# A change to a kernel

A Trainium2 kernel in raw Bass. Each change is traced through the code before it is run; then its result is given, and at the end why.

## The inputs

From the reference program:

~~~python
D_MODEL = 1024
BATCH = 1
SEQ = 256
DEPTH = 2
DEC_BATCH = 1
DEC_SEQ = 1024
PAST_LEN = 256
GRID_W = 64
HEAD_DIM = 64
A_HEADS = 8
A_KV_HEADS = 2
A_GROUP = A_HEADS // A_KV_HEADS
A_WIDTH = A_HEADS * HEAD_DIM
B_HEADS = 4
B_QK_DIM = 32
B_V_DIM = 64
B_WIDTH = B_HEADS * B_V_DIM
C_HEADS = 4
C_DK = 32
C_DV = 64
C_WIDTH = C_HEADS * C_DV
GATE_RANK = 16
GLA_TAU = 16.0
CHUNK = 64
D_MIX = A_WIDTH + B_WIDTH + C_WIDTH
Q_BLOCK = 128
ROPE_THETA = 10000.0
EPS = 1e-6
IN_SIZES = (A_WIDTH, A_KV_HEADS * HEAD_DIM, A_KV_HEADS * HEAD_DIM,
            B_HEADS * 2 * B_QK_DIM, B_HEADS * 2 * B_QK_DIM, B_WIDTH,
            C_HEADS * C_DK, C_HEADS * C_DK, C_WIDTH, 2 * GATE_RANK, D_MIX)
IN_WIDTH = sum(IN_SIZES)
kernel_name = 'hybrid_diffusion_parallel_heads_step'
~~~

The reference program's inputs, by name, type and shape:

~~~text
x_prompt: float32 [1, 256, 1024]
x_sample: float32 [1, 1024, 1024]
c: float32 [1, 1024]
cache_a_k: float32 [1, 2, 2, 256, 64]
cache_a_v: float32 [1, 2, 2, 256, 64]
cache_b_k: float32 [1, 2, 4, 256, 64]
cache_b_v: float32 [1, 2, 4, 256, 64]
state_c_fwd: float32 [1, 2, 4, 32, 64]
state_c_bwd: float32 [1, 2, 4, 32, 64]
c_ctx: float32 [1024]
w_mod: float32 [2, 1024, 3072]
b_mod: float32 [2, 3072]
g_pre: float32 [2, 1024]
g_post: float32 [2, 1024]
w_in: float32 [2, 1024, 3104]
w_out: float32 [2, 1024, 1024]
a_q_gain: float32 [2, 64]
a_k_gain: float32 [2, 64]
b_lambda_q1: float32 [2, 32]
b_lambda_k1: float32 [2, 32]
b_lambda_q2: float32 [2, 32]
b_lambda_k2: float32 [2, 32]
b_out_gain: float32 [2, 64]
c_gate_w_fwd: float32 [2, 16, 128]
c_gate_b_fwd: float32 [2, 128]
c_gate_w_bwd: float32 [2, 16, 128]
c_gate_b_bwd: float32 [2, 128]
c_out_gain: float32 [2, 64]
~~~

## The kernel

This version passes the check below. Parts that the changes do not touch are left out, as marked.

~~~python
from contextlib import ExitStack
import concourse.bass as bass
from concourse import mybir
F32 = mybir.dt.float32
F32R = mybir.dt.float32r
ACT = mybir.ActivationFunctionType
ALU = mybir.AluOpType
AX_X = mybir.AxisListType.X
P = 128
D_MODEL = 1024
DEPTH = 2
SEQ, DEC_SEQ, PAST = 256, 1024, 256
# ... lines 13 to 15 left out
B_HEADS, B_QK, B_V = 4, 32, 64
C_HEADS, C_DK, C_DV = 4, 32, 64
RANK, TAU = 16, 16.0
EPS = 1e-6
ROPE_THETA = 10000.0
KD = D_MODEL // P
TS = DEC_SEQ // P
TP = SEQ // P
T = TS + TP
TOK = T * P
NB = 512
# ... lines 27 to 30 left out
IN_WIDTH = U_COL0 + D_MODEL
BLOCKS = [("z", 2 * NB, NB), ("z", 0, NB), ("z", NB, NB), ("c", C_COL0, NB),
          ("u", U_COL0, NB), ("u", U_COL0 + NB, NB), ("lr", LR_COL0, P)]
Z_BLOCKS = 3
RING = 12
# ... lines 36 to 45 left out
class ProjectionFront:
    def __init__(self, nc, ctx, l, io, per, s):
        self.l, self.io, self.per, self.s = l, io, per, s
        self.stage = ctx.enter_context(nc.sbuf_tensor("w_stage", [P, STAGES, NB], F32))
        self.xs = ctx.enter_context(nc.sbuf_tensor("x_tiles", [P, 2, D_MODEL], F32))
        self.xn = ctx.enter_context(nc.sbuf_tensor("x_normed", [P, D_MODEL], F32))
        self.ss = ctx.enter_context(nc.sbuf_tensor("x_stats", [P, 3, T], F32))
        self.tp = [ctx.enter_context(nc.psum_tensor(f"h_tr{i}", [P, KD, P], F32)) for i in range(2)]
    def load_x(self, sp, t):
        s, io = self.s, self.io
        if t >= 2:
            sp.wait_ge(s["p_xn"], t - 1)
        new, old, r = ((io["y_sample"], io["x_sample"], t * P) if t < TS
                       else (io["y_prompt"], io["x_prompt"], (t - TS) * P))
        with sp.If(self.l < 1):
            sp.dma_start(self.xs[:, t % 2, :], old[r:r + P, :]).then_inc(s[f"p_x{t % 2}"], 16)
        with sp.Else():
            sp.dma_start(self.xs[:, t % 2, :], new[r:r + P, :]).then_inc(s[f"p_x{t % 2}"], 16)
    def load_w(self, sp, first, end):
        s = self.s
        for n in range(first, min(end, KD * len(BLOCKS))):
            (_, c0, cols), k = BLOCKS[n // KD], n % KD
            if n >= STAGES:
                sp.wait_ge(s["p_wlo"], n - STAGES + 1)
            sp.dma_start(self.stage[:, n % STAGES, 0:cols],
                         self.io["w_in"][bass.ds(self.l, 1), k * P:(k + 1) * P, c0:c0 + cols].rearrange("a p n -> (a p) n")
                         ).then_inc(s[f"p_w{n % STAGES}"], 16)
    def square(self, act, t):
        s, ss = self.s, self.ss
        act.wait_ge(s[f"p_x{t % 2}"], 16 * (t // 2 + 1))
        if t:
            act.wait_ge(s["p_turned"], t)
        act.activation(self.xn[:, :], self.xs[:, t % 2, :], ACT.Square, accum_out=ss[:, 0, t:t + 1]).then_inc(s["p_sq"], 1)
        act.wait_ge(s["p_sq"], t + 1)
        act.activation(ss[:, 1, t:t + 1], ss[:, 0, t:t + 1], ACT.Sqrt, bias=self.per["eps"][:, :],
                       scale=1.0 / D_MODEL).then_inc(s["p_std"], 1)
    def norm_x(self, dve, t):
        s, ss = self.s, self.ss
        dve.wait_ge(s["p_std"], t + 1)
        dve.reciprocal(ss[:, 2, t:t + 1], ss[:, 1, t:t + 1]).then_inc(s["p_rstd"], 1)
        dve.wait_ge(s["p_rstd"], t + 1)
        dve.tensor_scalar(self.xn[:, :], self.xs[:, t % 2, :], ss[:, 2, t:t + 1], None, ALU.mult).then_inc(s["p_xn"], 1)
    def turn(self, pe, t):
        s = self.s
        pe.wait_ge(s["p_xn"], t + 1)
        if t >= 2:
            pe.wait_ge(s["p_h32"], t - 1)
        for k in range(KD):
            mm = pe.transpose(self.tp[t % 2][:, k, :], self.xn[:, k * P:(k + 1) * P], self.per["ident"][:, :])
# ... lines 95 to 138 stand in the diff
            for i, name in enumerate(("b_lambda_q1", "b_lambda_k1", "b_lambda_q2", "b_lambda_k2")):
                sp.dma_start(lams[:, i, :], layer(io[name]).broadcast_to([P, B_QK])).then_inc(s["m_small"], 16)
            for i, name in enumerate(("a_q_gain", "a_k_gain", "b_out_gain", "c_out_gain")):
                sp.dma_start(per["gains"][:, i, :], layer(io[name]).broadcast_to([P, HEAD_DIM])).then_inc(s["m_small"], 16)
            for r in range(2):
                sp.dma_start(per["b_gain"][r * B_V:(r + 1) * B_V, :], layer(io["b_out_gain"]).rearrange("a d -> d a")).then_inc(s["m_small"], 16)
            sp.dma_start(lam_c[:, :], layer(io["lam_consts"]).broadcast_to([P, 2])).then_inc(s["m_small"], 16)
            C = C_HEADS * C_DK
            gw = per["gate_w"]
            sp.dma_start(gw[0:RANK, 0:C], layer(io["c_gate_w_fwd"]).rearrange("a r c -> (a r) c")).then_inc(s["m_small"], 16)
# ... lines 149 to 247 stand in the diff
            return ctx.enter_context(nc.sbuf_tensor(name, shape, dt))
        h_hi = sb("h_hi", [P, KD, TOK], F32R)
        h_lo = sb("h_lo", [P, KD, TOK], F32R)
        w_hi = sb("w_hi", [P, RING, NB], F32R)
        w_lo = sb("w_lo", [P, RING, NB], F32R)
        stage, tp = f.stage, f.tp
        h32 = sb("h32", [P, KD, P])
        zt = sb("z_raw", [P, 3, NB])
        zo = sb("z_out", [P, 3, NB])
        tm = sb("z_tmp", [P, 3, NB])
        hst = sb("head_stats", [P, 2, 3, A_HEADS])
        zp = [ctx.enter_context(nc.psum_tensor(f"z_acc{i}", [P, NB], F32)) for i in range(4)]
        block = ctx.enter_context(nc.Block())
        Zs, Us = io["Zs"], io["Us"]
        NW = KD * len(BLOCKS)
        def group(t):
            return 0 if t < TS else 1
        uses = []
        for b, (kind, _, _) in enumerate(BLOCKS):
# ... lines 267 to 274 left out
        first_use = {b: min(i for i, u in enumerate(uses) if u[0] == b) for b in range(len(BLOCKS))}
        last_use = {b: max(i for i, u in enumerate(uses) if u[0] == b) for b in range(len(BLOCKS))}
# ... lines 277 to 289 left out
        def _(sp):
            def store_z(b, t):
                i = b * T + t
                sp.wait_ge(s["p_zo"], i + 1)
                c0 = BLOCKS[b][1]
                sp.dma_start(Zs[tile_rows(t), c0:c0 + NB], zo[:, i % 3, :]).then_inc(s[f"p_out{i % 3}"], 16)
                if t >= TS:
                    rows = slice((t - TS) * P, (t - TS + 1) * P)
                    outs = {0: (), NB: (("new_a_k", 0, A_KV), ("new_a_v", A_KV * HEAD_DIM, A_KV)),
                            2 * NB: (("new_b_k", 0, B_HEADS), ("new_b_v", B_HEADS * B_V, B_HEADS))}[c0]
                    for name, c, heads in outs:
                        dst = io[name][bass.ds(l, 1), :, rows, :].rearrange("a h t d -> t (a h) d")
# ... lines 302 to 310 left out
            f.load_x(sp, 2)
            f.load_w(sp, STAGES, KD)
            f.load_x(sp, 3)
            for b, (kind, _, _) in enumerate(BLOCKS):
                for t in range(T):
                    if b == 0 and t + 4 < T:
                        f.load_x(sp, t + 4)
                    if t == 0:
                        f.load_w(sp, (b + 1) * KD, (b + 1) * KD + (KD if b else STAGES))
                    elif b == 0 and t == T - 4:
                        f.load_w(sp, KD + STAGES, 2 * KD)
# ... lines 322 to 331 left out
        def _(pe):
            def product(i, acc, lhs, rhs, b, w_first):
# ... lines 334 to 336 left out
                for k in range(KD):
# ... lines 338 to 341 left out
                    parts = ((h_hi, w_hi), (h_hi, w_lo), (h_lo, w_hi))
                    for q, (hh, ww) in enumerate(parts):
                        w_ap, h_ap = ww[:, slot, rhs if not w_first else lhs], hh[:, k, lhs if not w_first else rhs]
                        mm = pe.matmul(acc, w_ap if w_first else h_ap, h_ap if w_first else w_ap,
                                       start=(k == 0 and q == 0), stop=(k == KD - 1 and q == 2))
                        if last and q == 2 and k < KD - 1:
                            mm.then_inc(s["p_wfree"], 1)
                mm.then_inc(s["p_acc"], 1)
            f.turn(pe, 1)
            for i, (b, what, j) in enumerate(uses):
                acc = zp[i % 4]
                if b == 0:
                    pe.wait_ge(s["p_h"], j + 1)
                if what == "z":
                    product(i, acc[:, :], tile_rows(j), slice(0, NB), b, False)
                elif what == "cv":
                    product(i, acc[:, 0:2 * P], tile_rows(j), slice(2 * P, 4 * P), b, False)
                else:
                    m = 0 if what == "lr" else int(what[-1])
                    tb = tok_block(j)
                    product(i, acc[:, 0:tb.stop - tb.start], slice(m * P, (m + 1) * P), tb, b, True)
                if b == 0 and j + 2 < T:
                    f.turn(pe, j + 2)
        @block.scalar
        def _(act):
            def hi_h(t):
                act.wait_ge(s["p_h32"], t + 1)
                act.copy(h_hi[:, :, tile_rows(t)], h32[:, :, :]).then_inc(s["p_hhi"], 1)
            def hi_w(n):
                cols = BLOCKS[n // KD][2]
# ... lines 372 to 374 left out
                act.copy(w_hi[:, n % RING, 0:cols], stage[:, n % STAGES, 0:cols]).then_inc(s["p_whi"], 1)
            def evacuate(i):
                b, what, j = uses[i]
                act.wait_ge(s["p_acc"], i + 1)
                acc = zp[i % 4]
                if what == "z":
                    if i >= 3:
                        act.wait_ge(s["p_zo"], i - 2)
                    if BLOCKS[b][1] <= NB:
# ... lines 384 to 386 left out
                        act.activation(tm[:, 0, 0:w], acc[:, 0:w], ACT.Square)
                    act.copy(zt[:, i % 3, :], acc[:, :]).then_inc(s["p_ev"], 1)
                elif what[0] == "u":
# ... lines 390 to 392 left out
                    act.activation(zo[:, q % 3, 0:n], acc[:, 0:n], ACT.Silu).then_inc(s["p_ev"], 1)
                elif what == "cv":
                    act.copy(per["cv"][:, j, :], acc[:, 0:2 * P]).then_inc(s["p_ev"], 1)
                else:
                    tb = tok_block(j)
                    rows = 2 * RANK if what == "lr" else P
                    dst = per["lrT"] if what == "lr" else per["cqT"] if what == "cT0" else per["ckT"]
                    act.copy(dst[0:rows, tb], acc[0:rows, 0:tb.stop - tb.start]).then_inc(s["p_ev"], 1)
            def head_std(i):
# ... lines 402 to 406 left out
                act.activation(hst[:, i % 2, 1, 0:heads], hst[:, i % 2, 0, 0:heads], ACT.Sqrt, bias=per["eps"][:, :],
# ... lines 408 to 431 left out
        def _(pool):
            for n in range(NW):
                cols = BLOCKS[n // KD][2]
                pool.wait_ge(s["p_whi"], n + 1)
                pool.tensor_tensor(w_lo[:, n % RING, 0:cols], stage[:, n % STAGES, 0:cols],
                                   w_hi[:, n % RING, 0:cols].bitcast(F32), ALU.subtract).then_inc(s["p_wlo"], 1)
        @block.vector
        def _(dve):
# ... lines 440 to 446 left out
                    ins = dve.tensor_scalar(h32[:, k, :], tp[t % 2][:, k, :], per["h_scale"][:, g, k:k + 1],
                                            per["h_shift"][:, g, k:k + 1], ALU.mult, ALU.add)
                ins.then_inc(s["p_h32"], 1)
            def lo_h(t):
                dve.wait_ge(s["p_hhi"], t + 1)
                dve.tensor_tensor(h_lo[:, :, tile_rows(t)], h32[:, :, :], h_hi[:, :, tile_rows(t)].bitcast(F32),
                                  ALU.subtract).then_inc(s["p_h"], 1)
# ... lines 454 to 469 left out
            def head_sums(i):
                c0 = BLOCKS[i // T][1]
# ... lines 472 to 476 left out
                dve.tensor_reduce(hst[:, i % 2, 0, 0:heads], heads_view(tm[:, 0, 0:w], heads), AX_X,
                                  ALU.add).then_inc(s["p_hss"], 1)
            def finish_tile(i):
                b, t = divmod(i, T)
                c0 = BLOCKS[b][1]
# ... lines 482 to 530 left out
CHUNK = 64
NC_S, NC_P = DEC_SEQ // CHUNK, SEQ // CHUNK
S_SLOTS = NC_S + 1 + NC_P + 1
def gla_block(nc, l, io, per, mid, att, s):
    CD, CV = C_HEADS * C_DK, C_HEADS * C_DV
    with ExitStack() as ctx:
        def sb(name, shape, dt=F32):
            return ctx.enter_context(nc.sbuf_tensor(name, shape, dt))
        def ps(name):
            return ctx.enter_context(nc.psum_tensor(name, [P, NB], F32))
# ... lines 541 to 552 left out
        post = sb("post_by_row", [2 * KD, P])
# ... lines 554 to 567 left out
        def _(sp):
# ... lines 569 to 571 left out
            for d, name in enumerate(("state_c_fwd", "state_c_bwd")):
                for h in range(C_HEADS):
                    sp.dma_start(st[h * C_DK:(h + 1) * C_DK, d, 0, h * C_DV:(h + 1) * C_DV],
                                 io[name][bass.ds(l, 1), h, :, :].rearrange("a x y -> (a x) y")).then_inc(s["g_st0"], 16)
            sp.wait_ge(s["g_post"], 1)
            sp.dma_start(io["Gs"].rearrange("g (k p) -> (g k) p", p=P), post[:, :]).then_inc(s["g_stored"], 16)
# ... lines 578 to 586 left out
        def _(pe):
            pe.transpose(tr_ps[0:2 * KD, 0:P], per["post"][:, :, :].rearrange("p g k -> p (g k)"), per["ident"][:, :]).then_inc(s["g_postT"], 1)
            for i in range(T // 2):
                if i >= 2:
                    pe.wait_ge(s["g_min"], i - 1)
                for t in (2 * i, 2 * i + 1):
                    mm = pe.matmul(cum_ps[i % 2][:, (t % 2) * 2 * CD:(t % 2 + 1) * 2 * CD], per["lrT"][:, tile_rows(t)],
                                   per["gate_w"][:, :], start=True, stop=True)
                mm.then_inc(s["g_pre"], 1)
            pe.wait_ge(s["g_gate"], 1)
            def running_sums(t):
# ... lines 598 to 601 left out
                for d in range(2):
                    mm = pe.matmul(cum_ps[t % 2][:, d * P:(d + 1) * P], gate[:, t, d * CD:(d + 1) * CD], per["tri"][:, d, :],
                                   start=True, stop=True)
                mm.then_inc(s["g_cum"], 1)
            running_sums(0)
            running_sums(1)
            for t in range(T):
                b = t % 2
                pe.wait_ge(s["g_mul"], t + 1)
                if t == 0:
                    pe.wait_ge(s["g_post"], 1)
                if t:
                    pe.wait_ge(s["g_k2t"], t)
                for d in range(2):
                    mm = pe.transpose(tr_ps[:, d * P:(d + 1) * P], kt[:, b, 1, d, :], per["ident"][:, :])
# ... lines 617 to 629 left out
                for c in range(2):
                    rows = slice(c * CHUNK, (c + 1) * CHUNK)
                    for d in range(2):
                        mm = pe.matmul(ds_ps[c][:, d * CV:(d + 1) * CV], k2t[rows, b, d, :], per["cv"][rows, t, :],
# ... lines 634 to 638 left out
                for h in range(C_HEADS):
                    cols = slice(h * C_DV, (h + 1) * C_DV)
                    for d in range(2):
                        mm = pe.matmul(o_ps[:, cols], am[:, b, d, h, :], per["cv"][:, t, cols], start=(d == 0), stop=(d == 1))
                mm.then_inc(s["g_o"], 1)
            for n, t in enumerate(backward):
# ... lines 645 to 649 left out
                for c in range(2):
                    for d in range(2):
                        mm = pe.matmul(cum_ps[n % 2][c * CHUNK:(c + 1) * CHUNK, 0:CV], qt[:, t, d, c * CHUNK:(c + 1) * CHUNK],
# ... lines 653 to 671 left out
        def _(act):
# ... lines 673 to 684 left out
            def exps(t):
# ... lines 686 to 695 left out
                for d in range(2):
                    for c in range(2):
                        cols = slice(c * CHUNK, (c + 1) * CHUNK)
# ... lines 699 to 713 left out
        def _(dve):
# ... lines 715 to 730 left out
            def both(ap):
                return ap.unsqueeze(1).broadcast_to([P, 2, P])
# ... lines 733 to 786 left out
KT_S = (PAST + DEC_SEQ) // P
# ... lines 788 to 795 left out
PREP_Q, PREP_MAX, PREP_LAST = 3, 6, 27
# ... lines 797 to 804 left out
def attention_front(nc, ctx):
    def sb(name, shape, dt=F32):
        return ctx.enter_context(nc.sbuf_tensor(name, shape, dt))
# ... lines 808 to 823 left out
    src = io["Zs"][:, bass.ds(c, w)].rearrange("(t p) d -> p t d", p=P)
    first = 0 if what == "q" else PAST // P
# ... lines 826 to 829 left out
        c0 = (h % 2) * B_QK if (u == "B" and what == "k") else 0
        src = cache[bass.ds(l, 1), bass.ds(head, 1), :, bass.ds(c0, w)].rearrange("a b (t p) d -> p (a b t) d", p=P)
# ... lines 832 to 839 left out
    def do(ins):
        n[0] += 1
        ins.then_inc(s["a_pool"], 1)
        pool.wait_ge(s["a_pool"], chain0 + n[0])
    def copy(dst, src):
        one = per["one"][:, :].unsqueeze(2).broadcast_to(list(src.shape))
        return pool.tensor_tensor(dst, src, one, ALU.mult)
# ... lines 847 to 869 left out
def attention_block(nc, l, io, per, mid, att, s):
    A, B = "A", "B"
    KR = {A: P, B: 3 * B_QK + 2}
    SCALE = {A: float(HEAD_DIM) ** -0.5, B: float(B_QK) ** -0.5}
    with ExitStack() as ctx:
        def sb(name, shape, dt=F32):
            return ctx.enter_context(nc.sbuf_tensor(name, shape, dt))
# ... lines 877 to 882 left out
        acc = sb("prob_sums", [P, 2, DEC_SEQ])
# ... lines 884 to 890 left out
        ob = ctx.enter_context(nc.psum_tensor("att_out", [P, NB], F32))
# ... lines 892 to 961 left out
        def _(pe):
            def prep(p, i):
# ... lines 964 to 971 left out
                if i < PREP_Q:
                    for j in range(4):
                        mm = pe.matmul(bank[:, j * P:(j + 1) * P], kst[u][:, 4 * i + j, :], per["ident_r"][:, :],
                                       start=True, stop=True)
                elif i < PREP_MAX or i >= PREP_LAST:
                    g = i - (PREP_Q if i < PREP_MAX else PREP_LAST)
                    src = qst2 if u == A and i >= PREP_LAST else qst[u]
                    for t in range(4 * g, min(4 * g + 4, T)):
                        mm = pe.matmul(bank[:, (t - 4 * g) * P:(t - 4 * g + 1) * P], src[:, t, :], per["ident_r"][:, :],
                                       start=True, stop=True)
                else:
                    m, rows = i - PREP_MAX, P if u == A else 3 * B_QK
                    if m < 2 * TS:
                        parts = [(m // 2, (m % 2) * NB, NB)]
                    else:
                        q0 = 2 * (m - 2 * TS)
                        keys0 = 2 * NB if q0 < TS else KT_S * P
                        parts = [(q0, keys0, SEQ), (q0 + 1, keys0, SEQ)]
                    for x, (t, k0, n) in enumerate(parts):
                        mm = pe.matmul(bank[:, x * SEQ:x * SEQ + n], qT[u][0:rows, tile_rows(t)], kT[u][0:rows, k0:k0 + n],
                                       start=True, stop=True)
                mm.then_inc(s["a_work"], 1)
            def scores(p, i, c):
# ... lines 995 to 1002 left out
                if j is not None:
                    parts = [(tile_rows(j), slice(c * NB, (c + 1) * NB), bank[:, :])]
                else:
                    parts = [(tile_rows(KT_S + k), slice(DEC_SEQ, TOK), bank[:, k * SEQ:(k + 1) * SEQ]) for k in range(2)]
                for keys, q, out in parts:
                    if u == A:
                        pe.matmul(out, kT[u][:, keys], qT[u][:, q], start=True, stop=False)
                        mm = pe.matmul(out, kT2[:, keys], qT2[u][:, q], start=False, stop=True)
                    else:
                        mm = pe.matmul(out, kT[u][:, keys], qT2[u][:, q], start=True, stop=True)
                mm.then_inc(s["a_scores"], 1)
            def weigh(p, i):
# ... lines 1015 to 1022 left out
                if j is not None:
                    for rows, q in halves(NB):
                        mm = pe.matmul(ob[rows, :], v[u][:, j, :], probs[:, q], start=(j == 0), stop=(j == KT_S - 1))
                    mm.then_inc(s["a_pv"], 1)
                else:
                    bank = work_bank(pe, prompt_use(p))
                    for what in range(2):
                        for k in range(2):
                            for rows, q in halves(P):
                                lhs = per["ones"][:, :] if what else v[u][:, KT_S + k, :]
                                mm = pe.matmul(bank[rows, what * P:(what + 1) * P], lhs,
                                               probs[:, k * SEQ + q.start:k * SEQ + q.stop], start=(k == 0), stop=(k == 1))
                    mm.then_inc(s["a_pv"], 1)
            def sums(p):
                bank = work_bank(pe, sums_use(p))
                for j in range(summed(p), KT_S):
                    last = pr[:, (p * STEPS + TILE_AT.index(j)) % NPB, :]
                    for rows, q in halves(NB):
                        pe.matmul(bank[rows, :], per["ones"][:, :], last[:, q], start=(j == summed(p)), stop=False)
                pe.wait_ge(s["a_add"], adds(p, LAST))
                for rows, q in halves(NB):
                    mm = pe.matmul(bank[rows, :], per["ones"][:, :], acc[:, p % 2, q], start=False, stop=True)
                mm.then_inc(s["a_sum"], 1)
# ... lines 1046 to 1080 left out
        def _(act):
            def stand(p, i):
# ... lines 1083 to 1085 left out
                if i < PREP_Q:
                    cols = slice(i * NB, (i + 1) * NB)
# ... lines 1088 to 1090 left out
                else:
                    g = i - (PREP_Q if i < PREP_MAX else PREP_LAST)
                    cols = slice(g * NB, min((g + 1) * NB, TOK))
# ... lines 1094 to 1111 left out
            def split_hi(u, h):
# ... lines 1113 to 1122 left out
                act.copy(qs[:, :, 0:w], q[:, :, :]).then_inc(s[f"a_hi{u}"], 1)
# ... lines 1124 to 1147 left out
        def _(dve):
            def maxima(p):
                u, h = of_unit(p)
                for i in range(PREP_MAX, PREP_LAST):
# ... lines 1152 to 1156 left out
                    if m < 2 * TS:
                        dst, src = nmx[:, m // 2, m % 2:m % 2 + 1], bank[:, :]
                    else:
                        q0 = 2 * (m - 2 * TS)
                        dst = nmx[:, q0:q0 + 2, 2] if q0 < TS else nm[:, TS:T]
                        src = bank[:, :].rearrange("p (t n) -> p t n", t=2)
                    dve.tensor_reduce(dst, src, AX_X, ALU.max, negate=True).then_inc(s["a_wkdve"], 1)
                wait_read(dve, prep_use(p, PREP_LAST - 1))
                dve.tensor_reduce(nm[:, 0:TS], nmx[:, 0:TS, :], AX_X, ALU.min).then_inc(s["a_own"], 1)
# ... lines 1166 to 1169 left out
                dve.tensor_tensor(mc[:, :, 1], nm[:, :], mc[:, :, 0].bitcast(F32), ALU.subtract).then_inc(s["a_nm"], 1)
            def weighted(p, o, r, first, n):
                u, h = of_unit(p)
                for c, (rows, _) in enumerate(halves(n)):
                    cols = slice(first + c * n, first + (c + 1) * n)
# ... lines 1175 to 1182 left out
                            ins = dve.scalar_tensor_tensor(out=dst, in0=o[rows, 0:n], scalar=per["neg_lam"][rows, 0:1],
                                                           in1=r[rows, 0:n], op0=ALU.mult, op1=ALU.mult)
# ... lines 1185 to 1232 left out
def output_block(nc, l, io, per, mid, s):
    KA, KB, KC = 4, 2, 2
    with ExitStack() as ctx:
        def sb(name, shape, dt=F32):
            return ctx.enter_context(nc.sbuf_tensor(name, shape, dt))
        w_hi = sb("wo_hi", [P, KD, D_MODEL], F32R)
        w_lo = sb("wo_lo", [P, KD, D_MODEL], F32R)
        gp = sb("post_rows", [P, 2, D_MODEL])
        su, wst = output_front(per)
# ... lines 1242 to 1249 left out
        m_hi = sb("mT_hi", [P, 2, KD, P], F32R)
        m_lo = sb("mT_lo", [P, 2, KD, P], F32R)
        tp = [ctx.enter_context(nc.psum_tensor(f"c_tr{i}", [P, KC, P], F32)) for i in range(2)]
        bs = [ctx.enter_context(nc.psum_tensor(f"b_sums{i}", [P, KB, P], F32)) for i in range(2)]
        yp = [ctx.enter_context(nc.psum_tensor(f"y_acc{i}", [P, D_MODEL], F32)) for i in range(2)]
# ... lines 1255 to 1263 left out
        def lo_part(eng, k):
            eng.wait_ge(s["o_whi"], k + 1)
            eng.tensor_tensor(w_lo[:, k, :], wst[k % 4][:, 0:D_MODEL], w_hi[:, k, :].bitcast(F32),
                              ALU.subtract).then_inc(s["o_wlo_dve" if k in BY_VECTOR else "o_wlo"], 1)
        @block.sync
        def _(sp):
# ... lines 1270 to 1272 left out
            def load_x(t):
                if t >= 2:
                    sp.wait_ge(s["o_y"], t - 1)
                new, old, r = ((io["y_sample"], io["x_sample"], t * P) if t < TS
                               else (io["y_prompt"], io["x_prompt"], (t - TS) * P))
                with sp.If(l < 1):
                    sp.dma_start(xt[:, t % 2, :], old[r:r + P, :]).then_inc(s[f"o_x{t % 2}"], 16)
                with sp.Else():
                    sp.dma_start(xt[:, t % 2, :], new[r:r + P, :]).then_inc(s[f"o_x{t % 2}"], 16)
# ... lines 1282 to 1285 left out
            for k in range(2, KD):
# ... lines 1287 to 1289 left out
                if k == 3:
                    load_x(0)
                    load_x(1)
            sp.wait_ge(s["g_stored"], 16)
            for g in range(2):
                sp.dma_start(gp[:, g, :], io["Gs"][g:g + 1, :].broadcast_to([P, D_MODEL])).then_inc(s["o_gp"], 16)
            next_su(2)
            for t in range(T):
                if t + 3 < T:
                    next_su(t + 3)
                if t + 2 < T:
                    load_x(t + 2)
# ... lines 1302 to 1305 left out
        def _(pe):
            def turn(t):
                if t >= 2:
                    pe.wait_ge(s["o_mix"], t - 1)
                for k in range(KC):
                    mm = pe.transpose(tp[t % 2][:, k, :], mid["oc"][:, t, k * P:(k + 1) * P], per["ident"][:, :])
                mm.then_inc(s["o_turned"], 1)
                pe.wait_ge(s["o_bsq"], t + 1)
                if t >= 2:
                    pe.wait_ge(s["o_bstd"], t - 1)
                pe.matmul(bs[t % 2][:, :, :].rearrange("p k t -> p (k t)"), per["pair_ones"][:, :],
                          bsq[:, :, :].rearrange("p k t -> p (k t)"), start=True, stop=True).then_inc(s["o_bss"], 1)
            turn(0)
            turn(1)
            turn(2)
            for t in range(T):
# ... lines 1322 to 1324 left out
                for c in range(2):
                    cols = slice(c * NB, (c + 1) * NB)
                    for k in range(KD):
                        if t == 0 and c == 0:
                            wait_lo(pe, k)
                        for q, (mm_, ww) in enumerate(((m_hi, w_hi), (m_hi, w_lo), (m_lo, w_hi))):
                            mm = pe.matmul(yp[t % 2][:, cols], mm_[:, t % 2, k, :], ww[:, k, cols],
                                           start=(k == 0 and q == 0), stop=(k == KD - 1 and q == 2))
                mm.then_inc(s["o_acc"], 1)
                if t + 3 < T:
                    turn(t + 3)
        @block.scalar
        def _(act):
            def b_std(t):
# ... lines 1339 to 1341 left out
                act.activation(bst[:, t % 2, :, :], bs[t % 2][:, :, :], ACT.Sqrt, bias=per["eps"][:, :],
                               scale=1.0 / B_V).then_inc(s["o_bstd"], 1)
            def hi(t):
                act.wait_ge(s["o_mix"], t + 1)
                if t >= 2:
                    act.wait_ge(s["o_acc"], t - 1)
                act.copy(m_hi[:, t % 2, :, :], mx[:, :, :]).then_inc(s["o_mhi"], 1)
            def w_split(k):
                act.wait_ge(s[f"o_w{k % 4}"], 16 * (k // 4 + 1))
                act.copy(w_hi[:, k, :], wst[k % 4][:, 0:D_MODEL]).then_inc(s["o_whi"], 1)
# ... lines 1352 to 1357 left out
            hi(0)
# ... lines 1359 to 1362 left out
            hi(1)
            for t in range(T):
# ... lines 1365 to 1371 left out
                act.activation(yst[:, 1, t:t + 1], yst[:, 0, t:t + 1], ACT.Sqrt, bias=per["eps"][:, :],
                               scale=1.0 / D_MODEL).then_inc(s["o_std"], 1)
                if t + 2 < T:
                    hi(t + 2)
# ... lines 1376 to 1381 left out
        def _(dve):
            do = Chain(dve, s["o_dve"])
            def b_diff(t):
# ... lines 1385 to 1387 left out
                do(dve.tensor_tensor(bd[:, t % 2, :, :], o[:, 0, :, tile_rows(t)], o[:, 1, :, tile_rows(t)], ALU.add))
                dve.tensor_tensor(bsq[:, :, :], bd[:, t % 2, :, :], bd[:, t % 2, :, :], ALU.mult).then_inc(s["o_bsq"], 1)
            def mix(t):
# ... lines 1391 to 1393 left out
                dve.scalar_tensor_tensor(out=bd[:, b, :, :], in0=bd[:, b, :, :], scalar=per["b_gain"][:, 0:1], in1=bst[:, b, :, :],
                                         op0=ALU.mult, op1=ALU.mult).then_inc(s["o_bn"], 1)
# ... lines 1396 to 1400 left out
                dve.tensor_tensor(mx[:, 0:KA, :], mid["oa"][:, :, tile_rows(t)], su[:, b, 0:KA, :], ALU.mult)
                dve.tensor_tensor(mx[:, KA:KA + KB, :], bd[:, b, :, :], su[:, b, KA:KA + KB, :], ALU.mult)
                dve.tensor_tensor(mx[:, KA + KB:, :], tp[b][:, :, :], su[:, b, KA + KB:, :], ALU.mult).then_inc(s["o_mix"], 1)
            def lo(t):
                dve.wait_ge(s["o_mhi"], t + 1)
                dve.tensor_tensor(m_lo[:, t % 2, :, :], mx[:, :, :], m_hi[:, t % 2, :, :].bitcast(F32),
                                  ALU.subtract).then_inc(s["o_mlo"], 1)
            def finish(t):
# ... lines 1409 to 1412 left out
                dve.scalar_tensor_tensor(out=yt[:, b, :], in0=yp[b][:, :], scalar=yst[:, 2, t:t + 1], in1=gp[:, g, :],
                                         op0=ALU.mult, op1=ALU.mult).then_inc(s["o_y1"], 1)
                dve.wait_ge(s["o_y1"], t + 1)
                dve.wait_ge(s[f"o_x{b}"], 16 * (t // 2 + 1))
                dve.tensor_tensor(yt[:, b, :], yt[:, b, :], xt[:, b, :], ALU.add).then_inc(s["o_y"], 1)
# ... lines 1418 to 1433 left out
def prologue_block(nc, io, per, s):
    with ExitStack() as ctx:
        crow = ctx.enter_context(nc.sbuf_tensor("cond_rows", [2 * KD, P], F32))
        tr = ctx.enter_context(nc.psum_tensor("cond_tr", [P, NB], F32))
        block = ctx.enter_context(nc.Block())
        loads = [(per["ident"][:, :], io["ident"]), (crow[0:KD, :], io["c"].rearrange("b (k p) -> (b k) p", p=P)),
                 (crow[KD:, :], io["c_ctx"].rearrange("(k p) -> k p", p=P)),
                 (per["tri"][:, :, :], io["tri"]), (per["bdmask"][:, :], io["bdmask"]),
                 (per["cosA"][:, :, :], io["ropeA"][0].rearrange("(t p) d -> p t d", p=P)),
                 (per["sinA"][:, :, :], io["ropeA"][1].rearrange("(t p) d -> p t d", p=P)),
                 (per["cosB"][:, :, :], io["ropeB"][0].rearrange("(t p) d -> p t d", p=P)),
                 (per["sinB"][:, :, :], io["ropeB"][1].rearrange("(t p) d -> p t d", p=P))]
        @block.sync
        def _(sp):
            for dst, src in loads:
                sp.dma_start(dst, src).then_inc(s["c_load"], 16)
        @block.vector
        def _(dve):
            dve.memset(per["eps"][:, :], EPS).then_inc(s["c_set"], 1)
            dve.memset(per["gate_w"][:, :], 0.0).then_inc(s["c_set"], 1)
            dve.memset(per["lrT"][2 * RANK:2 * RANK + 1, :], 1.0).then_inc(s["c_set"], 1)
            dve.memset(per["one"][:, :], 1.0).then_inc(s["c_set"], 1)
            dve.memset(per["ones"][:, :], 1.0).then_inc(s["c_set"], 1)
# ... lines 1457 to 1466 stand in the diff
            pe.transpose(tr[:, 0:2 * KD], crow[:, :], per["ident"][0:2 * KD, 0:2 * KD]).then_inc(s["c_tr"], 1)
        @block.scalar
        def _(act):
            act.wait_ge(s["c_tr"], 1)
            act.activation(per["cond"][:, :, :].rearrange("p k g -> p g k"), tr[:, 0:2 * KD].rearrange("p (g k) -> p g k", g=2),
# ... lines 1472 to 1478 stand in the diff
           "g_at", "g_dsm", "g_ds", "g_oi", "g_o", "g_oc", "g_inter", "g_act", "g_abs", "g_sx", "g_ln", "g_css", "g_cstd", "g_dve", "g_norm", "g_qbd", "g_qt", "g_bwd"]
        + ["a_ones", "a_rawA", "a_rawB", "a_vA", "a_vB", "a_splitA", "a_splitB", "a_pv", "a_pool", "a_work", "a_wkdve", "a_wkact",
           "a_nm", "a_exp", "a_scores", "a_out", "a_own", "a_rs", "a_hiA", "a_hiB", "a_add", "a_sum"]
        + ["o_mix", "o_su0", "o_su1", "o_y", "o_x0", "o_x1", "o_st0", "o_st1", "o_wlo", "o_wlo_dve", "o_w0", "o_w1", "o_w2", "o_w3", "o_gp", "o_mlo",
           "o_turned", "o_y1", "o_acc", "o_bsq", "o_bn", "o_bss", "o_bstd", "o_mhi", "o_whi", "o_sq", "o_std", "o_dve"]
        + [f"p_w{i}" for i in range(STAGES)] + [f"p_out{i}" for i in range(3)] + [f"p_new{i}" for i in range(3)])
def program(nc, io):
    with ExitStack() as ctx:
        def sb(name, shape, dt=F32):
            return ctx.enter_context(nc.sbuf_tensor(name, shape, dt))
        s = {n: ctx.enter_context(nc.semaphore(n)) for n in SEMS}
        per = {
            "ident": sb("ident", [P, P]), "ident_r": sb("ident_r", [P, P], F32R), "tri": sb("tri", [P, 2, P]), "bdmask": sb("bdmask", [P, C_HEADS]),
# ... lines 1492 to 1498 stand in the diff
            "cqT": sb("cqT", [P, TOK]), "ckT": sb("ckT", [P, TOK]), "cv": sb("cv", [P, T, C_HEADS * C_DV]),
        }
        io["Zs"] = nc.dram_tensor("z_scratch", [TOK, Z_COLS], F32).ap()
        io["Us"] = nc.dram_tensor("u_scratch", [D_MODEL, TOK], F32).ap()
        io["Gs"] = nc.dram_tensor("post_scratch", [2, D_MODEL], F32).ap()
        prologue_block(nc, io, per, s)
        with nc.Fori(0, DEPTH) as l:
            with ExitStack() as start:
                f = ProjectionFront(nc, start, l, io, per, s)
                modulation_block(nc, l, io, per, f, s)
                projection_block(nc, l, io, per, f, s)
            with ExitStack() as branch:
                mid = {n: branch.enter_context(nc.sbuf_tensor(n, shape, F32)) for n, shape in (
                    ("oa", [P, A_HEADS * HEAD_DIM // P, TOK]), ("ob", [P, 2, B_HEADS * B_V // P, TOK]), ("oc", [P, T, C_HEADS * C_DV]))}
                with ExitStack() as front:
# ... lines 1514 to 1518 left out
_OUTS = {"y_prompt": (1, SEQ, D_MODEL), "y_sample": (1, DEC_SEQ, D_MODEL),
# ... lines 1520 to 1522 left out
def shape_constants():
# ... lines 1524 to 1540 left out
    return {"ident": np.eye(P, dtype=f), "tri": tri, "bdmask": bd, "ropeA": rope(HEAD_DIM), "ropeB": rope(B_QK),
# ... lines 1542 to 1547 left out
    arrays, io = {}, {}
# ... lines 1549 to 1551 left out
        io[name] = nc.dram_tensor(f"in_{name}", a.shape, mybir.dt.from_np(a.dtype), kind="ExternalInput").ap()
    for name, shape in _OUTS.items():
        io[name] = nc.dram_tensor(f"out_{name}", shape, F32, kind="ExternalOutput").ap()
    for name in ("x_prompt", "x_sample", "y_prompt", "y_sample"):
        io[name] = io[name].rearrange("b t d -> (b t) d")
    for name in ("new_a_k", "new_a_v", "new_b_k", "new_b_v", "new_state_c_fwd", "new_state_c_bwd",
                 "cache_a_k", "cache_a_v", "cache_b_k", "cache_b_v", "state_c_fwd", "state_c_bwd"):
        io[name] = io[name].rearrange("b l h x y -> (b l) h x y")
# ... lines 1560 to 1562 left out
~~~

## The check

Each version is built for the chip and then run in the instruction-level simulator with its race detector on. The run must end, and the outputs must be finite and agree with the reference within bounds. A version can fail by a data race, a semaphore race, a deadlock, NaN or inf, wrong values, a read of memory that it has not written, or a refusal by the build. The simulator fills memory that was never written with NaN and refuses most reads of bytes that still belong to an earlier tile.

## Change 1, to the kernel above

~~~diff
--- before.py
+++ after.py
@@ -95,44 +95,36 @@
         mm.then_inc(s["p_turned"], 1)
 def modulation_block(nc, l, io, per, f, s):
     NT = 3 * KD
-    WST, WSP, KH = 4, 3, KD // 2
-    CH = 3 * D_MODEL // NB
-    MB = NB // P
+    PARTS = 3
+    HEAD = 2 * D_MODEL
     with ExitStack() as ctx:
         def sb(name, shape, dt=F32):
             return ctx.enter_context(nc.sbuf_tensor(name, shape, dt))
-        wst = sb("mod_w", [P, WST, KH, NB])
-        w_hi = sb("mod_w_hi", [P, WSP, KH, NB], F32R)
-        w_lo = sb("mod_w_lo", [P, WSP, KH, NB], F32R)
-        cond = sb("mod_cond", [P, KD, P], F32R)
-        parts = sb("mod_parts", [2 * 2, CH, NB])
+        w = sb("mod_w", [P, KD, 3 * D_MODEL])
+        cond = sb("mod_cond", [P, KD, 32])
+        parts = sb("mod_parts", [P, PARTS, NB])
         rows = sb("mod_rows", [NT + 2 * KD, P])
         lams = sb("mod_lams", [P, 4, B_QK])
         prod = sb("mod_prod", [P, 2, B_QK])
         dots = sb("mod_dots", [P, 2])
         lam_c = sb("mod_lam_c", [P, 2])
-        mod = sb("mod_cols", [P, 2, NT])
-        one_scale = sb("mod_one_scale", [P, 2, KD])
+        mod = sb("mod_cols", [P, 2, 2, KD])
         bcols = sb("mod_bcols", [P, NT + 2 * KD])
-        acc = [ctx.enter_context(nc.psum_tensor(f"mod_acc{i}", [P, NB], F32)) for i in range(2)]
+        acc = [ctx.enter_context(nc.psum_tensor(f"mod_acc{i}", [P, NB], F32)) for i in range(PARTS)]
         tr = ctx.enter_context(nc.psum_tensor("mod_tr", [P, NB], F32))
-        col = ctx.enter_context(nc.psum_tensor("mod_col", [P, 2 * KD, 4], F32))
-        gate_col = tr[:, 2 * NT:2 * NT + 4 * KD].rearrange("p (m s) -> p m s", s=4)
-        def sums(m0, m1):
-            return col[:, m0:m1, :] if m1 <= 2 * KD else gate_col[:, m0 - 2 * KD:m1 - 2 * KD, :]
+        bias_tr = tr[:, 0:NT + 2 * KD]
+        cols = tr[:, P:P + 16 * PARTS].rearrange("p (a m c g) -> p a m c g", a=PARTS, m=4, c=2)
         block = ctx.enter_context(nc.Block())
         def layer(ap):
             return ap[bass.ds(l, 1)]
         @block.sync
         def _(sp):
-            def load_w(i):
-                c, k0 = i // 2, (i % 2) * KH
-                if i >= WST:
-                    sp.wait_ge(s["m_lo"], i - WST + 1)
-                src = io["w_mod"][bass.ds(l, 1), k0 * P:(k0 + KH) * P, c * NB:(c + 1) * NB]
-                sp.dma_start(wst[:, i % WST, :, :], src.rearrange("a (k p) n -> p (a k) n", p=P)).then_inc(s[f"m_w{i % WST}"], 16)
-            for i in range(WST):
-                load_w(i)
+            def load_w(k, c0, c1):
+                sp.dma_start(w[:, k, c0:c1], io["w_mod"][bass.ds(l, 1), k * P:(k + 1) * P, c0:c1].rearrange("a p n -> (a p) n")
+                             ).then_inc(s[f"m_w{k}" if c0 == 0 else f"m_g{k}"], 16)
+            f.load_x(sp, 0)
+            for k in range(4):
+                load_w(k, 0, HEAD)
             sp.dma_start(rows[0:NT, :], layer(io["b_mod"]).rearrange("a (m p) -> (a m) p", p=P)).then_inc(s["m_small"], 16)
             sp.dma_start(rows[NT:NT + KD, :], layer(io["g_pre"]).rearrange("a (m p) -> (a m) p", p=P)).then_inc(s["m_small"], 16)
             sp.dma_start(rows[NT + KD:, :], layer(io["g_post"]).rearrange("a (m p) -> (a m) p", p=P)).then_inc(s["m_small"], 16)
@@ -149,99 +141,86 @@
             sp.dma_start(gw[RANK:2 * RANK, C:2 * C], layer(io["c_gate_w_bwd"]).rearrange("a r c -> (a r) c")).then_inc(s["m_small"], 16)
             sp.dma_start(gw[2 * RANK:2 * RANK + 1, 0:C], layer(io["c_gate_b_fwd"])).then_inc(s["m_small"], 16)
             sp.dma_start(gw[2 * RANK:2 * RANK + 1, C:2 * C], layer(io["c_gate_b_bwd"])).then_inc(s["m_small"], 16)
-            for i in range(WST, 2 * CH):
-                load_w(i)
-            f.load_x(sp, 0)
+            for k in range(4, KD):
+                load_w(k, 0, HEAD)
             f.load_x(sp, 1)
+            for k in range(KD):
+                load_w(k, HEAD, 3 * D_MODEL)
             f.load_w(sp, 0, STAGES)
         @block.tensor
         def _(pe):
-            def turn(c):
-                pe.wait_ge(s["m_evac"], c + 1)
-                for m in range(MB):
-                    mm = pe.transpose(sums(c * MB + m, c * MB + m + 1).rearrange("p m s -> p (m s)"), parts[:, c, m * P:(m + 1) * P], per["ident"][0:4, 0:4])
+            def products(pair, first, end):
+                for k in (2 * pair, 2 * pair + 1):
+                    pe.wait_ge(s[f"m_w{k}" if first == 0 else f"m_g{k}"], 16)
+                for a in range(first, end):
+                    for c in range(2):
+                        for r in range(2):
+                            x = 32 * (2 * c + r)
+                            n0 = (2 * a + c) * NB
+                            mm = pe.matmul(acc[a][x:x + 32, :], cond[:, 2 * pair + r, :], w[:, 2 * pair + r, n0:n0 + NB],
+                                           start=(pair == 0), stop=(pair == KD // 2 - 1), tile_position=(0, x))
+                    if pair == KD // 2 - 1:
+                        mm.then_inc(s["m_used"], 1)
+            def turn(a):
+                pe.wait_ge(s["m_evac"], a + 1)
+                for m in range(NB // P):
+                    mm = pe.matmul(cols[:, a, m, :, :].rearrange("p c g -> p (c g)"), parts[:, a, m * P:(m + 1) * P], per["sel"][:, :],
+                                   start=True, stop=True)
                 mm.then_inc(s["m_turned"], 1)
             pe.wait_ge(s["m_cond"], 2)
-            for i in range(2 * CH):
-                c = i // 2
-                pe.wait_ge(s["m_lo"], i + 1)
-                if i % 2 == 0 and c >= 2:
-                    pe.wait_ge(s["m_evac"], c - 1)
-                for kk in range(KH):
-                    for q, w in enumerate((w_hi, w_lo)):
-                        mm = pe.matmul(acc[c % 2][:, :], cond[:, (i % 2) * KH + kk, :], w[:, i % WSP, kk, :],
-                                       start=(i % 2 == 0 and kk == 0 and q == 0), stop=(i % 2 == 1 and kk == KH - 1 and q == 1))
-                mm.then_inc(s["m_used"], 1)
-                if i % 2 and c:
-                    turn(c - 1)
-                if i == WST:
-                    pe.wait_ge(s["m_small"], 16 * 18)
-                    pe.transpose(tr[:, 0:NT + 2 * KD], rows[:, :], per["ident"][0:NT + 2 * KD, 0:NT + 2 * KD]).then_inc(s["m_tr"], 1)
+            products(0, 0, 2)
+            pe.wait_ge(s["m_small"], 16 * 18)
+            pe.transpose(bias_tr, rows[:, :], per["ident"][0:NT + 2 * KD, 0:NT + 2 * KD]).then_inc(s["m_tr"], 1)
+            products(1, 0, 2)
             f.turn(pe, 0)
-            turn(CH - 1)
+            products(2, 0, 2)
+            products(3, 0, 2)
+            turn(0)
+            turn(1)
+            for pair in range(KD // 2):
+                products(pair, 2, 3)
+            turn(2)
         @block.scalar
         def _(act):
-            def hi(i):
-                act.wait_ge(s[f"m_w{i % WST}"], 16 * (i // WST + 1))
-                if i >= WSP:
-                    act.wait_ge(s["m_used"], i - WSP + 1)
-                act.copy(w_hi[:, i % WSP, :, :], wst[:, i % WST, :, :]).then_inc(s["m_hi"], 1)
-            for i in range(WSP):
-                hi(i)
-            for c in range(CH):
-                if c + 2 < CH:
-                    hi(2 * c + 3)
-                    act.wait_ge(s["m_used"], 2 * c + 2)
-                    act.copy(parts[:, c, :], acc[c % 2][0:4, :]).then_inc(s["m_evac"], 1)
-                    hi(2 * c + 4)
-                    if c == 1:
-                        act.wait_ge(s["m_dot"], 2)
-                        act.activation(dots[:, :], dots[:, :], ACT.Exp).then_inc(s["m_exp"], 1)
-                else:
-                    if c + 1 < CH:
-                        hi(2 * c + 3)
-                        f.square(act, 0)
-                    act.wait_ge(s["m_used"], 2 * c + 2)
-                    act.copy(parts[:, c, :], acc[c % 2][0:4, :]).then_inc(s["m_evac"], 1)
-            f.square(act, 1)
+            f.square(act, 0)
+            act.wait_ge(s["m_dot"], 2)
+            act.activation(dots[:, :], dots[:, :], ACT.Exp).then_inc(s["m_exp"], 1)
+            for a in range(PARTS):
+                act.wait_ge(s["m_used"], a + 1)
+                act.copy(parts[:, a, :], acc[a][:, :]).then_inc(s["m_evac"], 1)
+                if a == 1:
+                    f.square(act, 1)
         @block.vector
         def _(dve):
             do = Chain(dve, s["m_dve"])
-            do(dve.memset(cond[:, :, :].bitcast(F32), 0.0))
-            do(dve.tensor_copy(cond[:, :, 0:2], per["cond"][:, :, :]))
-            dve.tensor_tensor(cond[:, :, 2:4], per["cond"][:, :, :], cond[:, :, 0:2].bitcast(F32), ALU.subtract).then_inc(s["m_cond"], 2)
             def both(ap, n):
                 return ap.unsqueeze(1).broadcast_to([P, 2, n])
-            def columns(m0, m1):
-                out = mod[:, :, m0:m1]
-                for g0 in (0, 2):
-                    add = both(bcols[:, m0:m1], m1 - m0) if g0 == 0 else out
-                    do(dve.tensor_tensor(out, sums(m0, m1)[:, :, g0:g0 + 2].rearrange("p m g -> p g m"), add, ALU.add))
-            for i in range(2 * CH):
-                dve.wait_ge(s["m_hi"], i + 1)
-                dve.tensor_tensor(w_lo[:, i % WSP, :, :], wst[:, i % WST, :, :], w_hi[:, i % WSP, :, :].bitcast(F32),
-                                  ALU.subtract).then_inc(s["m_lo"], 1)
-                if i == WST:
-                    dve.wait_ge(s["m_small"], 16 * 18)
-                    do(dve.tensor_tensor(prod[:, :, :], lams[:, 0:4:2, :], lams[:, 1:4:2, :], ALU.mult))
-                    dve.tensor_reduce(dots[:, :], prod[:, :, :], AX_X, ALU.add).then_inc(s["m_dot"], 2)
-                if i == 2 * WST:
-                    dve.wait_ge(s["m_exp"], 1)
-                    do(dve.tensor_tensor(per["neg_lam"][:, :], dots[:, 1:2], dots[:, 0:1], ALU.subtract))
-                    do(dve.tensor_tensor(per["neg_lam"][:, :], per["neg_lam"][:, :], lam_c[:, 0:1], ALU.subtract))
-                    do(dve.tensor_scalar(per["b_gain"][:, :], per["b_gain"][:, :], lam_c[:, 1:2], None, ALU.mult))
-                    dve.wait_ge(s["m_tr"], 1)
-                    do(dve.tensor_copy(bcols[:, :], tr[:, 0:NT + 2 * KD]))
+            def add_bias(out, a):
+                for g in range(2):
+                    do(dve.tensor_tensor(out[:, g, :].rearrange("p (c m) -> p c m", c=2), cols[:, a, :, :, g].rearrange("p m c -> p c m"),
+                                         bcols[:, a * KD:(a + 1) * KD].rearrange("p (c m) -> p c m", c=2), ALU.add))
+            dve.memset(cond[:, :, :], 0.0).then_inc(s["m_cond"], 1)
+            dve.wait_ge(s["m_cond"], 1)
+            dve.tensor_copy(cond[:, :, 0:2], per["cond"][:, :, :]).then_inc(s["m_cond"], 1)
             f.norm_x(dve, 0)
-            dve.wait_ge(s["m_turned"], 2 * KD // MB)
-            columns(0, 2 * KD)
-            do(dve.tensor_copy(per["h_shift"][:, :, :], mod[:, :, 0:KD]))
-            do(dve.tensor_scalar(one_scale[:, :, :], mod[:, :, KD:2 * KD], 1.0, None, ALU.add))
-            do(dve.tensor_tensor(per["h_scale"][:, :, :], one_scale[:, :, :], both(bcols[:, NT:NT + KD], KD), ALU.mult))
+            dve.wait_ge(s["m_small"], 16 * 18)
+            do(dve.tensor_tensor(prod[:, :, :], lams[:, 0:4:2, :], lams[:, 1:4:2, :], ALU.mult))
+            dve.tensor_reduce(dots[:, :], prod[:, :, :], AX_X, ALU.add).then_inc(s["m_dot"], 2)
+            dve.wait_ge(s["m_exp"], 1)
+            do(dve.tensor_tensor(per["neg_lam"][:, :], dots[:, 1:2], dots[:, 0:1], ALU.subtract))
+            do(dve.tensor_tensor(per["neg_lam"][:, :], per["neg_lam"][:, :], lam_c[:, 0:1], ALU.subtract))
+            do(dve.tensor_scalar(per["b_gain"][:, :], per["b_gain"][:, :], lam_c[:, 1:2], None, ALU.mult))
+            dve.wait_ge(s["m_tr"], 1)
+            do(dve.tensor_copy(bcols[:, :], bias_tr))
+            dve.wait_ge(s["m_turned"], 2)
+            add_bias(per["h_shift"], 0)
+            add_bias(mod[:, 0, :, :], 1)
+            do(dve.scalar_tensor_tensor(out=per["h_scale"][:, :, :], in0=mod[:, 0, :, :], scalar=1.0, in1=both(bcols[:, NT:NT + KD], KD),
+                                        op0=ALU.add, op1=ALU.mult))
             f.norm_x(dve, 1)
-            dve.wait_ge(s["m_turned"], CH)
-            columns(2 * KD, NT)
-            do(dve.tensor_tensor(per["post"][:, :, :], mod[:, :, 2 * KD:], both(bcols[:, NT + KD:], KD), ALU.mult))
+            dve.wait_ge(s["m_turned"], 3)
+            add_bias(mod[:, 1, :, :], 2)
+            do(dve.tensor_tensor(per["post"][:, :, :], mod[:, 1, :, :], both(bcols[:, NT + KD:], KD), ALU.mult))
 def projection_block(nc, l, io, per, f, s):
     with ExitStack() as ctx:
         def sb(name, shape, dt=F32):
@@ -1457,10 +1436,13 @@
             dve.memset(per["pair_ones"][:, :], 0.0).then_inc(s["c_set"], 1)
             dve.wait_ge(s["c_load"], 16 * len(loads))
             dve.tensor_copy(per["ident_r"][:, :], per["ident"][:, :]).then_inc(s["c_set"], 1)
-            dve.wait_ge(s["c_set"], 7)
+            eye = per["ident"][:, :].rearrange("p (c r x) -> p c r x", c=2, r=2)
+            dve.tensor_tensor(per["sel"][:, :].rearrange("p (c g) -> p c g", c=2), eye[:, :, 0, 0:2], eye[:, :, 1, 0:2],
+                              ALU.add).then_inc(s["c_set"], 1)
+            dve.wait_ge(s["c_set"], 8)
             for r in range(2):
                 dve.memset(per["pair_ones"][r * B_V:(r + 1) * B_V, r * B_V:(r + 1) * B_V], 1.0).then_inc(s["c_set"], 1)
-            dve.wait_ge(s["c_set"], 9)
+            dve.wait_ge(s["c_set"], 10)
         @block.tensor
         def _(pe):
             pe.wait_ge(s["c_load"], 16 * len(loads))
@@ -1472,7 +1454,7 @@
                            ACT.Silu).then_inc(s["c_silu"], 1)
             act.wait_ge(s["c_silu"], 1)
 SEMS = (["c_load", "c_set", "c_tr", "c_silu"]
-        + ["m_small", "m_used", "m_tr", "m_dot", "m_exp", "m_dve"] + ["m_hi", "m_lo", "m_evac", "m_turned", "m_cond", "g_post", "g_postT", "g_stored"] + [f"m_w{i}" for i in range(4)]
+        + ["m_small", "m_used", "m_tr", "m_dot", "m_exp", "m_dve"] + ["m_evac", "m_turned", "m_cond", "g_post", "g_postT", "g_stored"] + [f"m_{x}{i}" for x in "wg" for i in range(KD)]
         + ["p_x0", "p_x1", "p_xn", "p_wlo", "p_whi", "p_zo", "p_ev", "p_turned", "p_h32", "p_hhi", "p_h", "p_acc", "p_wfree",
            "p_sq", "p_std", "p_hss", "p_hstd", "p_rstd", "p_dve"]
         + ["g_zero", "g_st0", "g_chain", "g_new", "g_min", "g_pre", "g_gate", "g_exp", "g_cum", "g_mul", "g_k2t", "g_tr", "g_am",
@@ -1492,7 +1474,7 @@
             "cosA": sb("cosA", [P, TS, HEAD_DIM]), "sinA": sb("sinA", [P, TS, HEAD_DIM]),
             "cosB": sb("cosB", [P, TS, B_QK]), "sinB": sb("sinB", [P, TS, B_QK]),
             "ones": sb("ones", [P, HEAD_DIM]), "pair_ones": sb("pair_ones", [P, P]), "b_gain": sb("b_gain", [P, 1]),
-            "cond": sb("cond", [P, KD, 2]), "eps": sb("eps", [P, 1]), "one": sb("one", [P, 1]),
+            "cond": sb("cond", [P, KD, 2]), "sel": sb("sel", [P, 4]), "eps": sb("eps", [P, 1]), "one": sb("one", [P, 1]),
             "gains": sb("gains", [P, 4, HEAD_DIM]), "neg_lam": sb("neg_lam", [P, 1]),
             "h_scale": sb("h_scale", [P, 2, KD]), "h_shift": sb("h_shift", [P, 2, KD]), "post": sb("post", [P, 2, KD]),
             "gate_w": sb("gate_w", [2 * RANK + 1, 2 * C_HEADS * C_DK]), "lrT": sb("lrT", [2 * RANK + 1, TOK]),
~~~

### Trace

1. The diff, hunk by hunk.
- Modulation set-up: `w_hi`, `w_lo`, the `wst` ring and `col` go. `w` [P,8,3072], `cond` [P,8,32] F32, `parts` [P,3,512], three `acc` banks and one `tr` bank (`bias_tr`, `cols`) come.
- Sync queue: `load_x(0)` moves first. Weights load per k as a head (columns 0..2047, `m_w{k}`) and a gate part (2048..3071, `m_g{k}`).
- Tensor queue: column-tiled fp32 products, with `turn` as a matmul against `per["sel"]`.
- Scalar queue: two squares, one Exp, three evacuations. Vector queue: `add_bias` and a fused `h_scale`.
- Prologue: `sel` is built and the `c_set` waits become 8 and 10. `SEMS` and `per` follow.

2. Space. `w` takes 8·3072·4 = 96 KiB, `cond` 1 KiB, `parts` 6 KiB, the rest about 2 KiB: near 105 KiB. The projection block is live with the same `per` and `f`. There `h_hi` and `h_lo` take 40 KiB each, `w_hi` and `w_lo` 24 KiB each, `h32` 4 KiB, and `zt`, `zo`, `tm` 18 KiB, which is 150 KiB. The peak is elsewhere, so modulation fits; `sel` adds 16 bytes. PSUM: `f.tp` is two tensors of 4 KiB, four banks; `acc` three and `tr` one make eight.

3. Prologue counts. The memsets of `eps`, `gate_w`, `lrT`, `one`, `ones`, `pair_ones` give 6, `ident_r` 7, `sel` 8, and two further memsets 10. The waits 8 and 10 match. `sel` reads `ident` after `c_load` reaches its full count. With `eye` as (c r x), x = 32, `sel[p, 2c+g]` is 1 at p = 64c+g and at p = 64c+32+g. It is complete before the block ends.

4. Products by hand. Pair 0, a=0: (c,r) = (0,0) writes partitions 0..31 from k=0, columns 0..511. (0,1) writes 32..63 from k=1, the same columns. (1,0) writes 64..95 from k=0, columns 512..1023. (1,1) writes 96..127 from k=1. Each has `start=True`, and each lies in its own quadrant. Could one start clear another's sum? The Trainium skill's PSUM page limits the clearing to the bank and the quadrants written, so no. Pairs 1 to 3 then add one k per quadrant, with stop at pair 3. Even k sits in r=0 and odd k in r=1. Every tile has row position 0, so the row-tile collision does not arise. Output start partition and `tile_position=(0, x)` agree.

5. Are all 128 rows of `acc` finite? `cond` is zeroed, `m_cond` reaches 1, then columns 0:2 are copied, and `m_cond` 2 releases the tensor engine. M is 32, so every row is written, with zeros in rows g ≥ 2. `parts` is therefore finite everywhere, and `sel` picks the two sums.

6. Column order. `turn(a)` multiplies `parts[:, a, m*P:(m+1)*P]`, [128,128], by `sel`, giving [128,4] in (c,g) order. Destination offsets are 128 + 16a + 4m + 2c + g; the last, a=2, m=3, ends at 175 of 512. Column block index is 4c+m, and `add_bias` reads "p m c -> p c m" against bias "(c m)". Part 0 is shift, part 1 scale, part 2 gate, as in the removed code. `h_scale` = (scale+1)·g_pre; `post` = gate·g_post. Each bias addition has only one PSUM input.

7. Semaphores. `m_small`: 3 row loads, 4 lambdas, 4 gains, 2 `b_gain`, 1 `lam_c`, 4 gate loads: 18, and both waiters ask for 16·18. `m_w0..7` and `m_g0..7` take one DMA each and are waited at 16. `m_used` reaches 1 and 2 in `products(3, 0, 2)`, and 3 in the last gate pair. The increment sits on the last of four matmuls, which complete in program order. `m_hi` and `m_lo` have no printed user left. The total is about 138 plus `STAGES`; that constant's line is left out. Clearing between layers stands on left-out lines; the removed code also counted from zero in each layer.

8. Can the queues block one another? The scalar engine squares tile 0 after `p_x0`. The vector engine finishes `m_cond`, then `norm_x(0)` raises `p_xn` to 1, which `f.turn(pe, 0)` needs. The vector engine then raises `m_dot` to 2, Exp raises `m_exp`, and the scalar engine waits `m_used` 1, 2. The tensor engine needs only weights before those. `turn(0)` and `turn(1)` take `m_evac` 1 and 2; `m_turned` reaches 2 for the vector engine. `f.square(act, 1)` needs `p_turned` 1, already raised by the tensor engine in program order. `norm_x(1)` waits `p_std` 2, and the gate turn waits `m_evac` 3. Every chain ends.

9. `xn` and the `acc` banks. Square 1 overwrites `xn` only after `p_turned` 1, and `norm_x(1)` only after `p_std` 2. Evacuation of `acc[0]` starts at `m_used` 1 while the tensor engine writes `acc[1]`, another bank. `acc[2]` is read after `m_used` 3.

10. The `tr` bank has two users. Does anything order `do(dve.tensor_copy(bcols[:, :], bias_tr))` before `turn(0)`? `turn(0)` waits `m_evac` 1; the scalar engine got there through `m_dot` and `m_used`, both reached without the copy. No edge exists. Likewise `turn(2)` waits `m_evac` 3, which does not depend on `add_bias(..., 0)` or `(..., 1)` reading `cols`. The bytes are disjoint: columns 0..39 against 128.., and 128..159 against 160..175. So no value can be overwritten, but the bank and quadrants are shared, and the PSUM page says different addresses there still collide when accessed at the same time.

11. Can they meet in time? The copy follows the small loads and a few tiny vector operations. `turn(0)` stands behind 1 MiB head loads k=4..7 and all the products of pairs 2 and 3. Four short bias additions follow `m_turned` 2, while `turn(2)` stands behind sixteen 512-column products, a last evacuation and the gate loads. Both gaps are microseconds against sub-microsecond reads. An overlap is unlikely; a check of order at bank granularity would still report it.

12. Operand legality. Operands are fp32 on both sides, N ≤ 512 within one bank, outputs in PSUM. `scalar_tensor_tensor` uses an immediate 1.0 and SBUF inputs starting at partition 0. Nothing is refused on the printed lines.

13. Weighing. Arithmetic, counts, space and progress close. The one exposure is step 10: unordered accesses to disjoint bytes of one bank, kept apart by the long weight loads and products. The riskiest new access is `turn(2)` writing `cols` beside `add_bias`; its bytes are closed by the separate `a` index in `cols`, its timing only by `pe.wait_ge(s["m_evac"], a + 1)` behind the gate products. A pass is the likelier forecast, with a bank-conflict report the main alternative.

Verdict before the run: it passes the check (chance of passing: 66 in 100).

### Result

The version failed with a data race.

~~~text
PsumBankConflict: PSUM bank conflict (core 0): PE WRITE(mod_tr) and the earlier DVE READ(mod_tr) both use PSUM bank 7, partitions 0-31, and nothing orders them: the earlier instruction is DVE instruction #20 and engine PE is only synchronized with DVE instructions through #16.
Prior Instruction I-413 : DVE TensorCopy wait:S[m_tr]>=1 out=[dt.float32@mod_bcols_set:[[40, 128], [1, 40]]] in=[dt.float32@mod_tr_set:[[512, 128], [1, 40]]]  update:S[m_dve]++1
Current Instruction I-335 :  PE Matmult wait:S[m_evac]>=1 out=[dt.float32@mod_tr_set+128:[[512, 128], [1, 4]]] in=[dt.float32@sel_set:[[4, 128], [1, 4]], dt.float32@mod_parts_set:[[1536, 128], [1, 128]]] start_tensor_calc=True stop_tensor_calc=True tile_size=(128, 128) tile_position=(0, 0) 
~~~

## Trying a fix

Step 10 found this: PE's I-335 is the first matmul of `turn(0)`, DVE's I-413 the `bcols` copy, instruction #20; PE's knowledge stops at #16, the `dots` reduction. `turn` needs `m_dve` 5 before parts 0 and 1, and 9 before part 2, whose bank `add_bias` reads.

~~~diff
--- before.py
+++ after.py
@@ -164,4 +164,5 @@
             def turn(a):
                 pe.wait_ge(s["m_evac"], a + 1)
+                pe.wait_ge(s["m_dve"], 5 if a < 2 else 9)
                 for m in range(NB // P):
                     mm = pe.matmul(cols[:, a, m, :, :].rearrange("p c g -> p (c g)"), parts[:, a, m * P:(m + 1) * P], per["sel"][:, :],
~~~

The fifth `do` is the `bcols` copy; four in the two `add_bias` calls reach 9. Increment 6 waits for `m_turned` 2, and the tenth follows the ninth's wait, so neither count races. The copy needs only `m_tr` and Exp, both earlier than `turn(0)`, so nothing deadlocks. The main risks are the left-out `Chain`, which likely counts from zero each layer, and a value error hidden so far. Chance of passing: 88 in 100.

The patched version passed the check.

The pass confirms that the two values order the uses of `tr`; it was not run on a chip. This cures the fault: `turn(0)` gives up its possible overlap with the copy, and `turn(2)` with the bias additions. The wait in `turn(1)` repeats a met condition. The forecast's "needs only `m_tr` and Exp" is false: `p_std` and `m_small` are waited for too. The lines of `Chain` are left out, so it is inferred that its count starts at zero in each layer and that each `do` waits for its own increment; the values 5 and 9 rest on this.

## Why change 1 failed

The message's rule decides the case: two engines on one bank and partitions conflict when unordered, even in disjoint columns. Before the change, `turn(4)` followed `pe.wait_ge(s["m_lo"], i + 1)` at i=11, and Vector issued that subtraction after the chained copy at i=8.

On a chip, the Trainium skill's PSUM page says simultaneous accesses collide, raising an error and returning wrong data; whether these would overlap is not run.

The trace in hindsight. Step 10 found the exact pair and concluded "No edge exists". Step 13 then went wrong. Step 11 weighed durations that nothing printed measures, and itself granted that a check at bank granularity "would still report it"; step 13 nevertheless called a pass "the likelier forecast". Microseconds of separation do not count as order, and the stated check fails a version by a data race.

The second pair in step 10, `turn(2)` against the earlier `add_bias` reads, is likewise unordered in the failing version. In the patched version the wait for `m_dve` 9 orders it.

Step 8 is false where it says that the tensor engine needs only weights before `m_used` 1 and 2: `products(2, 0, 2)` and `products(3, 0, 2)` stand behind `pe.wait_ge(s["m_small"], 16 * 18)` and `f.turn(pe, 0)`. The absence of a cycle still holds.

To carry over. Whenever two engines use one PSUM bank in the same 32-partition quadrant, whether they read or write, trace a chain of waits from each earlier access to the later one. Do this again when a change removes a semaphore or moves a tensor into another's bank. Disjoint columns and a long time gap are not an order.
